# A change to a kernel

A Trainium2 kernel in raw Bass. Each change is traced through the code before it is run; then its result is given, and at the end why.

## The inputs

From the reference program:

~~~python
D_MODEL = 1024
BATCH = 1
SEQ = 1024
DEPTH = 1
HEAD_DIM = 64
Q_BLOCK = 128
EPS = 1e-6
A_HEADS = 8
A_W = A_HEADS * HEAD_DIM
B_HEADS = 8
B_W = B_HEADS * HEAD_DIM
B_Q_RANK = 256
B_KV_RANK = 128
IDX_HEADS = 8
IDX_DIM = 32
IDX_TOPK_MAX = 256
C_GROUPS = ((128, 1), (512, 4), (2048, 16))
C_HEADS_PER_GROUP = 4
C_HEADS = C_HEADS_PER_GROUP * len(C_GROUPS)
C_W = C_HEADS * HEAD_DIM
IN_WIDTHS = (A_W, A_W, A_W, A_HEADS, A_W,
             B_Q_RANK, B_KV_RANK, IDX_DIM, IDX_HEADS, B_W,
             C_W, C_W, C_W, C_W,
             D_MODEL, D_MODEL, D_MODEL)
D_IN = sum(IN_WIDTHS)
kernel_name = "hybrid_fox_dsa_dilated_gated"
F32 = jnp.float32
_drawn_inputs = setup_inputs
def setup_inputs(seed: int = 0) -> dict:
    key = jax.random.key(seed)
    ks = jax.random.split(key, 16)
    nrm = lambda k, shape, fan_in: jax.random.normal(k, shape, F32) * (fan_in ** -0.5)
    return {
        "x": jax.random.normal(ks[0], (BATCH, SEQ, D_MODEL), F32),
        "norm_g": 1.0 + 0.05 * jax.random.normal(ks[1], (DEPTH, D_MODEL), F32),
        "w_in": nrm(ks[2], (DEPTH, D_MODEL, D_IN), D_MODEL),
        "b_forget": 1.0 + 0.5 * jax.random.normal(ks[3], (DEPTH, A_HEADS), F32),
        "g_cq": 1.0 + 0.05 * jax.random.normal(ks[4], (DEPTH, B_Q_RANK), F32),
        "w_uq": nrm(ks[5], (DEPTH, B_Q_RANK, B_W), B_Q_RANK),
        "w_uq_idx": nrm(ks[6], (DEPTH, B_Q_RANK, IDX_HEADS * IDX_DIM), B_Q_RANK),
        "g_ckv": 1.0 + 0.05 * jax.random.normal(ks[7], (DEPTH, B_KV_RANK), F32),
        "w_ukv": nrm(ks[8], (DEPTH, B_KV_RANK, 2 * HEAD_DIM), B_KV_RANK),
        "w_a": nrm(ks[9], (DEPTH, A_W, D_MODEL), A_W),
        "w_b": nrm(ks[10], (DEPTH, B_W, D_MODEL), B_W),
        "w_c": nrm(ks[11], (DEPTH, C_W, D_MODEL), C_W),
        "w_o": nrm(ks[12], (DEPTH, D_MODEL, D_MODEL), D_MODEL),
        "final_g": 1.0 + 0.05 * jax.random.normal(ks[13], (D_MODEL,), F32),
    }
def setup_inputs(seed=0):
    import zlib
    import numpy as np
    out = dict(_drawn_inputs(seed))
    spreads = {}
    factors = {'g_ckv': 6.884}
    for name, (base, spread) in spreads.items():
        noise = np.random.default_rng([zlib.crc32(name.encode()), seed]).standard_normal(out[name].shape)
        drawn = base * np.exp(spread * noise) if base else spread * noise
        out[name] = __import__('jax').numpy.asarray(drawn.astype(out[name].dtype))
    for name, factor in factors.items():
        out[name] = (out[name] * factor).astype(out[name].dtype)
    return out
~~~

## The kernel

This version passes the check below. Parts that the changes do not touch are left out, as marked.

~~~python
from contextlib import ExitStack
import numpy as np
import concourse.bass as bass
from concourse import mybir
P = 128
D = 1024
T = 1024
KC = D // P
TB = T // P
HALF = 512
HD = 64
A_HEADS, B_HEADS, C_HEADS, IDX_HEADS = 8, 8, 12, 8
# ... lines 13 to 24 left out
COL, at = {}, 0
# ... lines 26 to 29 left out
F32, F32R, BF16 = mybir.dt.float32, mybir.dt.float32r, mybir.dt.bfloat16
ALU = mybir.AluOpType
ACTF = mybir.ActivationFunctionType
AX = mybir.AxisListType
# ... lines 34 to 46 stand in the diff
    def ring():
        count["ring"] += 1
        return use(2 + count["ring"] % 2)
    def nxt(name, n=1):
        count[name] += n
        return count[name] - n
    def step(kind, **kw):
        plan.append((kind, kw))
        return kw
# ... lines 56 to 59 left out
    def tile_pieces(kind, c, src, chunks=KC, **kw):
        u = [use(0), use(1)]
        tiles[kind, c] = u
        def read(th):
            name = kind[0] if kind[0] in "zgw" and len(kind) == 2 else kind
            if name == "z":
                step("z", c=c, u=u, th=th, zn=nxt("z"), **kw)
                if th:
                    for t in range(2):
                        step("z_split", c=c, th=t, zn=count["z"] - 2 + t, hs=nxt("hs"), br=kw["br"])
            else:
                step(name, c=c, u=u, th=th, **kw)
        for base in range(0, chunks, 4):
            nk = min(4, chunks - base)
            last = base + nk == chunks
            blocks.append(dict(kind=kind, nk=nk, c=c, base=base, last=last, done=u[1]))
            n = len(blocks) - 1
            for th in range(2):
                step("block", n=n, base=base, nk=nk, u=u[th], th=th, first=base == 0, last=last, src=src)
                if last:
                    later.append(lambda th=th: read(th))
                    if not defer[0]:
                        flush_later()
                yield
    def tile(*args, **kw):
        for _ in tile_pieces(*args, **kw):
            pass
    fill, owed = [], [0.0]
    def pump(pieces):
        owed[0] += pieces
        while owed[0] >= 1 and fill:
            owed[0] -= 1
            flush_later()
            try:
                next(fill[0])
            except StopIteration:
                fill.pop(0)
                owed[0] += 1
        if not fill:
            owed[0] = 0.0
    def flush():
        while fill:
            pump(1)
        flush_later()
# ... lines 104 to 110 stand in the diff
                units[s].update(S=nxt("S"), unit=nxt("unit"))
                units_seen.append(units[s])
                plan.append(("logits", units[s]))
# ... lines 114 to 125 stand in the diff
                x["groups"] = []
                for c0 in range(0, chunks, 4):
# ... lines 128 to 136 stand in the diff
        units, before = [], {}
        for ch in range(NCH[br]):
            def v_turns(ch=ch):
# ... lines 140 to 144 left out
            at = len(units)
            before.setdefault(at, []).append(v_turns)
            for hh in range(2):
                if br == "a":
                    def bcast(h=2 * ch + hh):
                        tiles["negc", h] = [ring(), ring()]
                        step("c_bcast", h=h, u=tiles["negc", h])
                    before.setdefault(max(0, len(units) - 1), []).append(bcast)
                for b in range(TB):
                    W = {0: P * min(b + 1, 2), 1: P * (b % 2 + 1), 2: P}[ch // 2] if br == "c" else P * (b + 1)
                    units.append(dict(br=br, ch=ch, hh=hh, b=b, W=W))
        softmax_run(units, before, 0.8)
# ... lines 157 to 162 stand in the diff
            share = []
# ... lines 164 to 172 stand in the diff
                yield from tile_pieces("g" + br, c + 1, "h", br=br)
            if br == "b" and c == KC - 2:
                step("m_split", chunks=range(4))
            yield from tile_pieces("w" + br, c, "y", chunks=n, br=br, gate=tiles["g" + br, c])
            if br == "b" and c == KC - 2:
                step("m_split", chunks=range(4, KC - 2))
    step("phase", name="x")
    for th in range(2):
# ... lines 181 to 212 left out
    for g in range(3):
        for half in range(2):
            step("stat_turn", g=g, half=half, use=ring())
    fill.append(merge("c"))
# ... lines 217 to 244 stand in the diff
    tiles, units = info["tiles"], info["units"]
    with ExitStack() as ctx:
        def sb(name, shape, dt=F32, es=ctx):
            return es.enter_context(nc.sbuf_tensor(name, shape, dt))
        def psum(name, cols):
            return ctx.enter_context(nc.psum_tensor(name, [P, cols], F32))
        def sem(name):
            return ctx.enter_context(nc.semaphore(name))
        hs = sb("hs", [P, 2, KC, T], F32R)
# ... lines 254 to 260 stand in the diff
        band = sb("band", [P, 2 * P])
        pairs = sb("pairs", [P, P])
        gn = sb("gn", [P, KC])
# ... lines 264 to 277 stand in the diff
                    sb(name + "_below", [P, int(kib * 256)], F32, es)
                return sb(name, shape, dt, es)
        xn, junk = at(0, "xn", [P, TB, D]), at(36, "junk", [P, D])
# ... lines 281 to 284 left out
        c_raw = [at(k, f"c_raw{n}", [P, T]) for n, k in enumerate((28, 32, 48))]
        c_tmp, small = at(40, "c_tmp", [P, 2, T]), at(86, "small", [P, T])
# ... lines 287 to 290 left out
        Y = {"c": at(0, "yc", [P, 6, T]), "a": at(0, "ya", [P, 4, T]), "b": at(64, "yb", [P, 4, T])}
        Q = {"c": [at(k, f"qc{k}", [P, T]) for k in (24, 36)], "a": [at(k, f"qa{k}", [P, T]) for k in (80, 16)]}
        K = {"c": [at(k, f"kc{k}", [P, T]) for k in (28, 40)], "a": [at(k, f"ka{k}", [P, T]) for k in (84, 20)]}
        V = {"c": [at(k, f"vc{k}", [P, TB, P]) for k in (32, 44)], "a": [at(k, f"va{k}", [P, TB, P]) for k in (88, 24)],
             "b": at(96, "vb", [P, TB, HD])}
        VT = {"c": at(48, "vtc", [P, T]), "a": at(92, "vta", [P, T])}
# ... lines 297 to 308 stand in the diff
        ms = at(56, "ms", [P, 2, T])
        mT = at(16, "mT", [P, KC, T])
        wo_hl = [at(64, "wo0", [P, 2, KC, HALF], F32R), at(16, "wo1", [P, 2, KC, HALF], F32R)]
# ... lines 312 to 314 left out
        bank = [psum(f"bank{i}", HALF) for i in range(4)]
# ... lines 316 to 322 left out
        consts_in, fg_in, xo_in = sem("consts_in"), sem("fg_in"), sem("xo_in")
        x_in = [sem(f"x_in{i}") for i in range(2)]
        m_stored, m_loaded = [sem(f"m_stored{i}") for i in range(2)], [sem(f"m_loaded{i}") for i in range(2)]
        pw_in = sem("pw_in")
        raw_in = [sem(f"raw_in{i}") for i in range(RAW)]
        w_high, w_low, w_used = sem("w_high"), sem("w_low"), sem("w_used")
        bank_full = [sem(f"bank_full{i}") for i in range(4)]
        bank_free = [sem(f"bank_free{i}") for i in range(4)]
        s_full, s_free, logit_ready = sem("s_full"), sem("s_free"), sem("logit_ready")
        high_ready, low_ready = sem("high_ready"), sem("low_ready")
        pool_consts, pool_causal, pool_srow = sem("pool_consts"), sem("pool_causal"), sem("pool_srow")
        ones_ready, ssq_ready, var_ready, sd_ready, xs_ready = (sem(n) for n in
            ("ones_ready", "ssq_ready", "var_ready", "sd_ready", "xs_ready"))
# ... lines 336 to 341 stand in the diff
        st_d, st_e, share_ready = sem("st_d"), sem("st_e"), sem("share_ready")
        z_tanh, z_mul, mixed = sem("z_tanh"), sem("z_mul"), sem("mixed")
        kv_in, qb_in = sem("kv_in"), [sem(f"qb_in{i}") for i in range(2)]
        bias_b = sem("bias_b")
        m_high, m_low, o_full, o_free, res_ready = (sem(n) for n in ("m_high", "m_low", "o_full", "o_free", "res_ready"))
        o_ssq, o_var, o_sd, out_ready, stored = (sem(n) for n in ("o_ssq", "o_var", "o_sd", "out_ready", "stored"))
        act_chain, dve_chain = sem("act_chain"), sem("dve_chain")
        ended = {e: sem(f"ended_{e}") for e in ("pe", "act", "dve", "pool")}
        def full(eng, u):
            eng.wait_ge(bank_full[u[0]], u[1] + 1)
        def freed(eng, u):
            eng.wait_ge(bank_free[u[0]], u[1] + 1)
        def claim(pe, u):
            if u[1]:
                pe.wait_ge(bank_free[u[0]], u[1])
# ... lines 357 to 371 left out
        for n, b in enumerate(blocks):
            rows = slice(b.get("base", 0) * P, (b.get("base", 0) + b["nk"]) * P)
# ... lines 374 to 376 left out
            if kind == "wo":
                src = [(None, w_o[0][c * P:(c + 1) * P, b["half"] * HALF:(b["half"] + 1) * HALF])]
            elif kind == "small":
                src = [(0, cols(w_in[0], COL["fa"], 32)), (32, cols(w_in[0], COL["widx"], 32)),
                       (64, cols(w_in[0], COL["kidx"], 32)), (96, cols(w_in[0], COL["kidx"], 32))]
            elif kind in ("wa", "wb", "wc"):
                src = [(0, cols({"wa": w_a, "wb": w_b, "wc": w_c}[kind][0], c * P))]
            else:
                src = [(0, cols(w_in[0], COL[kind] + (c if kind != "ckv" else 0) * P))]
            arrived[n % RAW] += 16 * len(src)
            loads.append((src, arrived[n % RAW]))
        def v_tokens(br, ch, t, b):
            g = ch // 2 if br == "c" else 0
            if g == 1:
                return t.rearrange("q (x r) -> q r x", r=4)[:, b // 2, (b % 2) * P:(b % 2 + 1) * P]
            return t[:, b * P:(b + 1) * P]
# ... lines 393 to 395 left out
        def logit_bias(u):
# ... lines 397 to 399 left out
                return score_of(u["b"])
            return bmc[:, u["hh"], 0:P] if u["ch"] // 2 == 2 else bmc[:, u["hh"], 2 * P - u["W"]:2 * P]
        def stats_of(u):
# ... lines 403 to 410 stand in the diff
        last_low = {"w" + br: max(z["hs"] for z in steps["z_split"] if z["br"] == br) + 1 for br in "cab"}
        split_of = {(z["br"], z["c"], z["th"]): z["hs"] for z in steps["z_split"]}
        mix_base = {"a": 0, "b": 2 * KC}
        b_low = max(r["hs"] for r in steps["rms_norm"]) + 2
        last_S, last_pv, last_unit = {}, {}, {}
        for u in units:
            last_S[u["br"], u["ch"]] = u["S"]
            last_pv[u["br"], u["ch"]] = u["pv"]
# ... lines 419 to 431 stand in the diff
            with nc.allow_non_contiguous_dma(reason="parameters, one value per partition"):
                sp.dma_start(gn[:], norm_g[0].rearrange("(k p) -> p k", p=P)).then_inc(consts_in, 16)
                sp.dma_start(gq[:, 0:2], g_cq[0].rearrange("(k p) -> p k", p=P)).then_inc(consts_in, 16)
# ... lines 435 to 457 left out
        def _(pool):
            g = nc.gpsimd
            chain = [0]
            def then(ins):
                chain[0] += 1
                ins.then_inc(pool_consts, 1)
                pool.wait_ge(pool_consts, chain[0])
# ... lines 465 to 488 left out
            for kind, a in plan:
# ... lines 490 to 514 left out
                elif kind == "rms_sum" and a["name"] == "cq":
                    pool.wait_ge(pw_high, 1)
                    for r in range(2):
                        ins = g.tensor_tensor(uq_hl[:, 1, :, :, r, :], uq_raw[:], uq_hl[:, 0, :, :, r, :].bitcast(F32),
                                          ALU.subtract)
                    ins.then_inc(pw_low, 1)
                    for r in range(4):
                        ins = g.tensor_tensor(ix_hl[:, 1, :, :, r, :], ix_raw[:], ix_hl[:, 0, :, :, r, :].bitcast(F32),
                                          ALU.subtract)
                    ins.then_inc(pw_low, 1)
                    for r, s in ((0, 0), (1, 0), (2, 1)):
                        ins = g.tensor_tensor(ukv_hl[:, 1, r, :], ukv_raw[:, s, :], ukv_hl[:, 0, r, :].bitcast(F32),
# ... lines 527 to 558 left out
        def _(pe):
# ... lines 560 to 564 left out
            for kind, a in plan:
# ... lines 566 to 617 left out
                elif kind == "b_k":
                    pe.wait_ge(pw_low, 3)
                    pe.wait_ge(low_ready, b_low)
                    for th, u in enumerate(a["u"]):
                        claim(pe, u)
                        ts = slice(th * HALF, (th + 1) * HALF)
# ... lines 624 to 633 left out
                elif kind in ("b_q", "i_q"):
                    w, u, th = (uq_hl if kind == "b_q" else ix_hl), a["u"], a["th"]
                    claim(pe, u)
                    ts = slice(th * HALF, (th + 1) * HALF)
# ... lines 638 to 653 left out
                elif kind == "v_turn":
# ... lines 655 to 657 left out
                    claim(pe, a["use"])
                    for j in range(4):
                        ins = pe.transpose(bank[a["use"][0]][:, j * P:(j + 1) * P],
# ... lines 661 to 671 stand in the diff
                    if br != "b" and a["b"] == 0 and a["hh"] == 0:
                        for w in "qk":
                            for u in tiles[w + br, a["ch"]]:
# ... lines 675 to 678 left out
                    if a["S"] >= 2:
                        pe.wait_ge(s_free, a["S"] - 1)
# ... lines 681 to 687 left out
                    else:
                        rows = slice(HD * a["hh"], HD * a["hh"] + HD)
# ... lines 690 to 706 left out
                elif kind == "turn":
                    pe.wait_ge(s_free, a["S"] + 1)
                    pr = PR[a["br"]][:, a["unit"] % 2]
                    for grp in a["groups"]:
# ... lines 711 to 714 left out
                        ins.then_inc(bank_full[grp["use"][0]], 1)
                elif kind == "pv":
# ... lines 717 to 724 left out
                        first = a["b"] // 2 * 2
                    for grp in a["groups"]:
                        for j in range(grp["nc"]):
# ... lines 728 to 743 stand in the diff
                        pe.wait_ge(s_free, units_c[-1]["S"] + 1)
                    for j in range(4):
                        b = 4 * a["half"] + j
                        ins = pe.transpose(bank[a["use"][0]][0:8, j * P:(j + 1) * P],
                                           stat[:, a["g"], b].rearrange("p a h -> p (a h)"), ident[:])
                    ins.then_inc(bank_full[a["use"][0]], 1)
                elif kind == "stat_back":
# ... lines 751 to 753 left out
                    for i in range(TB):
                        for g in range(3):
                            o = (i * 3 + g) * 8
# ... lines 757 to 776 stand in the diff
                    pe.wait_ge(s_free, a["S"])
                    for half in range(2):
                        if half == 0:
# ... lines 780 to 797 left out
        def _(act):
# ... lines 799 to 801 left out
            def then(ins):
                chain[0] += 1
                ins.then_inc(act_chain, 1)
                act.wait_ge(act_chain, chain[0])
            def split_high(upto):
                while done[0] < min(upto, len(blocks)):
# ... lines 808 to 811 left out
                    if b["kind"] == "wo":
                        dst = wo_hl[b["half"]][:, 0, b["c"], :]
                        src = w_raw[:, n % RAW].rearrange("p k c -> p (k c)")
                    else:
                        if n >= SPL:
                            block_done(act, n - SPL)
                        dst, src = w_hl[:, n % SPL, 0, 0:b["nk"], :], w_raw[:, n % RAW, 0:b["nk"], :]
                    A(dst, src, ACTF.Copy).then_inc(w_high, 1)
            k = 0
            for kind, a in plan:
# ... lines 822 to 870 left out
                elif kind == "rms_norm":
                    for c in range(a["n"]):
# ... lines 873 to 875 left out
                        for th in range(2):
                            ts = slice(th * HALF, (th + 1) * HALF)
                            A(dst[:, ts], c_raw[ch][:, ts], ACTF.Copy).then_inc(high_ready, 1)
                elif kind == "forget":
                    act.wait_ge(rms_y, 3)
                    act.wait_ge(consts_in, 64)
                    for u in tiles["small", 0]:
                        freed(act, u)
                    e = c_tmp[0:A_HEADS, 0, :]
# ... lines 885 to 890 stand in the diff
                elif kind == "b_k":
                    for th, u in enumerate(a["u"]):
                        full(act, u)
                        A(iq_st[:, 0, th * HALF:(th + 1) * HALF], bank[u[0]][:], ACTF.Copy).then_inc(high_ready, 1)
                elif kind == "b_v":
                    u = a["u"][0]
                    full(act, u)
                    A(v_st[:].rearrange("p b d -> p (b d)"), bank[u[0]][:], ACTF.Copy).then_inc(bank_free[u[0]], 1)
# ... lines 899 to 919 left out
                elif kind in ("qc", "qa", "kc", "ka", "vc", "va"):
# ... lines 921 to 927 left out
                    d, src = dst[:, th * HALF:(th + 1) * HALF], bank[th][:]
                    if br == "c" and a["c"] // 2 == 2:
                        d = dst[:].rearrange("p (c u) -> p u c", c=16)[:, 32 * th:32 * th + 32, :]
                        src = src.rearrange("p (u c) -> p u c", c=16)
# ... lines 932 to 956 left out
                elif kind == "exp":
                    act.wait_ge(logit_ready, a["unit"] + 1)
# ... lines 959 to 961 left out
                    A(PR[a["br"]][:, a["unit"] % 2, 0:a["W"]], slot[a["S"] % 2][:, 0:a["W"]], ACTF.Exp, bias=mx,
                      scale=-1.0, accum_out=dn).then_inc(s_free, 1)
                elif kind == "turn":
                    for grp in a["groups"]:
                        if grp["tp"] % 2 or a["br"] == "a":
                            full(act, grp["use"])
                            turned_room(act, grp)
# ... lines 969 to 995 stand in the diff
                    y, src = statT[:, g, :], bank[a["use"][0]][0:8, :]
                    if g == 0:
                        y = y[:, half * HALF:(half + 1) * HALF]
                    elif g == 1:
                        y = y.rearrange("q (x r) -> q r x", r=4)[:, 2 * half:2 * half + 2, :]
                        src = src.rearrange("q (r x) -> q r x", r=2)
                    else:
                        y = y.rearrange("q (u c) -> q c u", c=16)[:, 8 * half:8 * half + 8, :]
                        src = src.rearrange("q (c u) -> q c u", c=8)
                    A(y, src, ACTF.Copy).then_inc(bank_free[a["use"][0]], 1)
                elif kind == "stat_back":
                    full(act, a["use"])
                    A(natS[:].rearrange("p i g a h -> p (i g a h)"), bank[a["use"][0]][:, 0:TB * 24],
                      ACTF.Copy).then_inc(bank_free[a["use"][0]], 1)
                    act.wait_ge(st_d, 1)
# ... lines 1011 to 1018 stand in the diff
                    if c:
                        act.wait_ge(low_ready, split_of[br, c - 1, th] + 1)
                    A(tm[:, 2 * th, :], bank[th][:], ACTF.Tanh, scale=0.5).then_inc(z_tanh, 1)
                elif kind == "z_split":
                    th = a["th"]
                    act.wait_ge(z_mul, a["zn"] + 1)
                    A(YH[a["br"]][:, a["c"], th * HALF:(th + 1) * HALF], tm[:, 2 * th + 1, :], ACTF.Copy).then_inc(high_ready, 1)
                elif kind == "g":
                    br, c, th = a["br"], a["c"], a["th"]
                    full(act, a["u"][th])
                    if c < 2:
                        act.wait_ge(low_ready, last_low["w" + br])
# ... lines 1031 to 1054 left out
        def _(dve):
# ... lines 1056 to 1058 left out
            def then(ins):
                chain[0] += 1
                ins.then_inc(dve_chain, 1)
                dve.wait_ge(dve_chain, chain[0])
            def split_low(upto):
                while done[0] < min(upto, len(blocks)):
# ... lines 1065 to 1068 left out
                    if b["kind"] == "wo":
                        hi, lo = wo_hl[b["half"]][:, 0, b["c"], :], wo_hl[b["half"]][:, 1, b["c"], :]
                        src = w_raw[:, n % RAW].rearrange("p k c -> p (k c)")
                    else:
                        hi, lo = w_hl[:, n % SPL, 0, 0:b["nk"], :], w_hl[:, n % SPL, 1, 0:b["nk"], :]
                        src = w_raw[:, n % RAW, 0:b["nk"], :]
# ... lines 1075 to 1077 left out
            def select(us):
                credit[0] += us
                while at_round[0] < len(rounds):
# ... lines 1081 to 1090 left out
                    if r == ROUNDS - 1:
                        then(v.tensor_scalar(score_of(i), score_of(i), 0.66 * TAKEN, NEG, ALU.is_ge, ALU.mult))
                        dve.wait_ge(pool_srow, 1)
                        then(v.scalar_tensor_tensor(score_of(i), score_of(i), float(-P * i), srow[:, 0:P * (i + 1)],
# ... lines 1095 to 1100 stand in the diff
                                       ALU.subtract).then_inc(m_low, 1)
            rate = (0.0, 0.0)
            k = 0
            for kind, a in plan:
                if kind == "phase":
                    k += 1
                    if a["name"] == "b":
                        select(1e9)
                    if k > 1:
# ... lines 1110 to 1115 stand in the diff
                            v.tensor_scalar(rstd[:, 0, hb], ssq[:, hb], 1.0 / D, EPS, ALU.mult, ALU.add).then_inc(var_ready, 1)
                            dve.wait_ge(sd_ready, th + 1)
                            then(v.reciprocal(rstd[:, 2, hb], rstd[:, 1, hb]))
                            for i in range(4 * th, 4 * th + 4):
                                v.tensor_scalar(xn[:, i, :], xn[:, i, :], rstd[:, 2, i:i + 1], None,
                                                ALU.mult).then_inc(xs_ready, 1)
# ... lines 1122 to 1130 stand in the diff
                    dve.wait_ge(high_ready, a["hs"] + 1)
                    ts = slice(a["th"] * HALF, (a["th"] + 1) * HALF)
                    b = a["use"][0]
                    v.scalar_tensor_tensor(hs[:, 1, a["kc"], ts], bank[b][:], gn[:, a["kc"]:a["kc"] + 1],
                                           hs[:, 0, a["kc"], ts].bitcast(F32), ALU.mult,
                                           ALU.subtract).then_inc(low_ready, 1)
                    dve.wait_ge(low_ready, a["hs"] + 1)
                    dve.sem_inc(bank_free[b], 1)
# ... lines 1139 to 1154 left out
                elif kind == "rms_norm":
                    for c in range(a["n"]):
                        ch = a["first_chunk"] + c
                        v.scalar_tensor_tensor(c_raw[ch][:], c_raw[ch][:], gq[:, ch:ch + 1], c_tmp[:, 0, :], ALU.mult,
                                               ALU.mult).then_inc(rms_y, 1)
                    dve.wait_ge(rms_y, a["first_chunk"] + a["n"])
                    for c in range(a["n"]):
                        ch = a["first_chunk"] + c
                        hl = ckv_hl if ch == 2 else cq_hl[:, :, ch, :]
                        for th in range(2):
                            ts = slice(th * HALF, (th + 1) * HALF)
                            dve.wait_ge(high_ready, a["hs"] + 2 * c + th + 1)
                            low_of(hl[:, 1, ts], c_raw[ch][:, ts], hl[:, 0, ts])
                elif kind == "forget":
# ... lines 1169 to 1176 stand in the diff
                elif kind == "natural":
                    for half, u in enumerate(a["u"]):
                        full(dve, u)
                        v.tensor_copy(wnat[:, 4 * half:4 * half + 4, :],
                                      bank[u[0]][:].rearrange("p (j c) -> p j c", j=4)[:, :, 32:32 + IDX_HEADS]
                                      ).then_inc(bank_free[u[0]], 1)
                elif kind == "b_k":
                    for th, u in enumerate(a["u"]):
                        ts = slice(th * HALF, (th + 1) * HALF)
                        dve.wait_ge(high_ready, a["hs"] + th + 1)
# ... lines 1187 to 1190 left out
                elif kind in ("b_q", "i_q"):
# ... lines 1192 to 1195 left out
                    ts = slice(th * HALF, (th + 1) * HALF)
                    dve.wait_ge(high_ready, a["hs"] + 1)
                    for p0, p1 in spans:
                        ins = v.scalar_tensor_tensor(q_t[p0:p1, ts], bank[u[0]][p0:p1, :], scale,
# ... lines 1200 to 1216 left out
                elif kind == "logits":
                    dve.wait_ge(s_full, a["S"] + 1)
                    if a["br"] == "a" and a["b"] == 0:
                        for u in tiles["negc", 2 * a["ch"] + a["hh"]]:
                            freed(dve, u)
                    if a["br"] == "c":
                        dve.wait_ge(bm_ready, 2 * a["ch"] + a["hh"] + 1)
# ... lines 1224 to 1227 left out
                elif kind == "turn":
                    for grp in a["groups"]:
                        if grp["tp"] % 2 == 0 and a["br"] != "a":
                            full(dve, grp["use"])
                            turned_room(dve, grp)
                            b = grp["use"][0]
# ... lines 1234 to 1247 stand in the diff
                    dn = [natS[:, :, g, 1, :] for g in range(3)]
                    then(v.tensor_tensor(mxS[:], nm[0], nm[1], ALU.min))
                    then(v.tensor_tensor(mxS[:], mxS[:], nm[2], ALU.min))
                    for g in range(3):
                        ins = v.tensor_tensor(eS[:, g], mxS[:], nm[g], ALU.subtract)
# ... lines 1253 to 1255 left out
                        then(v.tensor_tensor(wS[:, g], eS[:, g], dn[g], ALU.mult))
                    then(v.tensor_tensor(wS[:, 0], wS[:, 0], wS[:, 1], ALU.add))
                    then(v.tensor_tensor(wS[:, 0], wS[:, 0], wS[:, 2], ALU.add))
# ... lines 1259 to 1268 stand in the diff
                    z = tm[:, 2 * th, :]
# ... lines 1270 to 1280 stand in the diff
                    ts = slice(th * HALF, (th + 1) * HALF)
                    dve.wait_ge(high_ready, a["hs"] + 1)
                    low_of(YL[br][:, c, ts], tm[:, 2 * th + 1, :], YH[br][:, c, ts])
                elif kind == "w":
                    br, c, th = a["br"], a["c"], a["th"]
                    ts = slice(th * HALF, (th + 1) * HALF)
# ... lines 1287 to 1325 left out
def kernel(**inputs):
# ... lines 1327 to 1332 left out
    for name in _INS:
        a = _np.ascontiguousarray(inputs[name])
        arrays[f"in_{name}_dram"] = a
        args.append(nc.dram_tensor(f"in_{name}_dram", a.shape, _mybir.dt.from_np(a.dtype), kind="ExternalInput").ap())
    for i, (shape, dtype) in enumerate(_OUTS):
        dt = _mybir.dt.from_np(_np.dtype(dtype))
        args.append(nc.dram_tensor(f"out_{i}_dram", shape, dt, kind="ExternalOutput").ap())
# ... lines 1340 to 1342 left out
~~~

## The check

Each version is built for the chip and then run in the instruction-level simulator with its race detector on. The run must end, and the outputs must be finite and agree with the reference within bounds. A version can fail by a data race, a semaphore race, a deadlock, NaN or inf, wrong values, a read of memory that it has not written, or a refusal by the build. The simulator fills memory that was never written with NaN and refuses most reads of bytes that still belong to an earlier tile.

## Change 1, to the kernel above

~~~diff
--- before.py
+++ after.py
@@ -34,13 +34,15 @@
 RAW = 3
 SPL = 3
 PTS = 4
+LOW = 32
+ROWS = LOW + C_HEADS
 NCH = {"a": 4, "b": 4, "c": 6}
 def c_slope(h):
     return float(np.float32(2.0 ** (-8.0 * (h + 1) / C_HEADS)))
 def build_plan():
     plan, uses, blocks = [], [0] * 4, []
-    count = {"ring": 0, "tp": 0, "hs": 0, "S": 0, "unit": 0, "stage": 0, "z": 0}
-    tiles, unit_of_tp, units_seen, y_turn_of = {}, [], [], []
+    count = {"ring": 0, "tp": 0, "hs": 0, "S": 0, "unit": 0, "z": 0}
+    tiles, unit_of_tp, units_seen = {}, [], []
     def use(b):
         uses[b] += 1
         return b, uses[b] - 1
@@ -104,7 +106,7 @@
     def softmax_run(units, before, rate):
         n = len(units)
         defer[0] = True
-        for s in range(n + 4):
+        for s in range(n + 3):
             for f in before.get(s, []):
                 f()
             if s < n:
@@ -114,12 +116,9 @@
             if 1 <= s <= n:
                 plan.append(("exp", units[s - 1]))
             pump(rate)
-            if 3 <= s <= n + 2:
-                x = units[s - 3]
-                if x["b"] % 4 == 0:
-                    count["stage"] += 1
-                x["pv"], x["stage"] = ring(), count["stage"] - 1
-                plan.append(("pv", x))
+            if s >= 3:
+                units[s - 3]["pv"] = ring()
+                plan.append(("pv", units[s - 3]))
             if 2 <= s <= n + 1:
                 x = units[s - 2]
                 chunks = x["W"] // P
@@ -128,9 +127,6 @@
                     x["groups"].append(dict(use=ring(), tp=nxt("tp"), c0=c0, nc=min(4, chunks - c0)))
                     unit_of_tp.append(x)
                 plan.append(("turn", x))
-            if s >= 4 and units[s - 4]["b"] % 4 == 3:
-                y_turn_of.append(ring())
-                step("y_turn", use=y_turn_of[-1], x=units[s - 4])
             flush_later()
         defer[0] = False
     def attend(br, after):
@@ -157,6 +153,9 @@
         flush()
     def qkv(br, ch):
         return [tile_pieces(w + br, ch, "h") for w in "qkv"]
+    def share_turns(br):
+        for half in range(2):
+            step("share_turn", br=br, half=half, use=ring(), hs=nxt("hs"))
     def merge(br):
         n = NCH[br]
         for c in range(n):
@@ -164,9 +163,9 @@
             pieces = tile_pieces("z" + br, c, "h", br=br, share=share)
             for k, _ in enumerate(pieces):
                 yield
-                if k == 1 and br == "c":
+                if k == 1:
                     share.extend([ring(), ring()])
-                    step("share", c=c, u=share)
+                    step("share", br=br, c=c, u=share)
         yield from tile_pieces("g" + br, 0, "h", br=br)
         for c in range(KC):
             if c + 1 < KC:
@@ -217,28 +216,30 @@
     pump(1)
     step("stat_back", use=ring())
     pump(1)
-    for half in range(2):
-        step("share_turn", half=half, use=ring())
+    share_turns("c")
     step("phase", name="c_merge")
     flush()
     step("phase", name="a")
     attend("a", lambda: [])
     step("phase", name="b")
+    share_turns("a")
     fill.append(merge("a"))
     pump(3)
     softmax_run([dict(br="b", ch=h // 2, hh=h % 2, b=b, W=(b + 1) * P, h=h)
                  for h in range(B_HEADS) for b in range(TB)], {}, 1.0)
     flush()
     step("phase", name="b_merge")
-    for _ in merge("b"):
-        pass
+    fill.append(merge("b"))
+    pump(2)
+    share_turns("b")
+    flush()
     step("phase", name="o")
     first_wo = len(blocks)
     for half in range(2):
         for cc in range(KC):
             blocks.append(dict(kind="wo", nk=4, c=cc, half=half))
     step("final", first=first_wo, uses=list(uses), S=count["S"])
-    return plan, blocks, dict(unit_of_tp=unit_of_tp, units=units_seen, y_turns=y_turn_of, tiles=tiles, first_wo=first_wo)
+    return plan, blocks, dict(unit_of_tp=unit_of_tp, units=units_seen, tiles=tiles, first_wo=first_wo)
 def hybrid_layer_kernel(nc, x, norm_g, w_in, b_forget, g_cq, w_uq, w_uq_idx, g_ckv, w_ukv, w_a, w_b, w_c, w_o, final_g,
                         out):
     plan, blocks, info = build_plan()
@@ -254,7 +255,8 @@
         w_raw = sb("w_raw", [P, RAW, 4, P])
         w_hl = sb("w_hl", [P, SPL, 2, 4, P], F32R)
         score = sb("score", [P, P * TB * (TB + 1) // 2])
-        cumT = sb("cumT", [A_HEADS, T])
+        rowsT = sb("rowsT", [ROWS, T], F32R)
+        sel = sb("sel", [ROWS, A_HEADS, HD], F32R)
         ident = sb("ident", [P, P])
         ident_b = sb("ident_b", [P, P], BF16)
         tri_b = sb("tri_b", [P, P], BF16)
@@ -264,14 +266,12 @@
         gq = sb("gq", [P, 3])
         bf = sb("bf", [A_HEADS, 1])
         wnat = sb("wnat", [P, TB, IDX_HEADS])
+        den = wnat
         top8 = sb("top8", [P, 8])
         stat = sb("stat", [P, 3, TB, 2, 4])
         nmax = sb("nmax", [P, 8])
-        den = sb("den", [P, 8])
-        rden = sb("rden", [P, 8])
         ssq = sb("ssq", [P, TB])
         rstd = sb("rstd", [P, 3, TB])
-        stage = sb("stage", [P, 2, 4, HD])
         def at(kib, name, shape, dt=F32):
             with ExitStack() as es:
                 if kib:
@@ -297,12 +297,12 @@
         PR = {"c": at(52, "pc", [P, 2, 2 * P]), "a": at(28, "pa", [P, 2, T]), "b": at(32, "pb", [P, 2, T])}
         PT = {"c": at(54, "ptc", [P, PTS, 4, P]), "a": at(36, "pta", [P, PTS, 4, P]), "b": at(40, "ptb", [P, PTS, 4, P])}
         bmc = at(62, "bmc", [P, 2, 2 * P])
-        negc, selA = at(44, "negc", [P, 2, T]), at(52, "selA", [A_HEADS, A_HEADS, P])
+        negc, selA = at(44, "negc", [P, 2, T]), at(52, "selA", [ROWS, A_HEADS, P], F32R)
         khb, qb, srow = at(80, "khb", [P, 2, T], F32R), at(88, "qb", [P, 2, T], F32R), at(76, "srow", [P, T])
         statT, natS = at(24, "statT", [8, 3, T]), at(36, "natS", [P, TB, 3, 2, 4])
         eS, wS, shareN = at(37, "eS", [P, 3, TB, 4]), at(38, "wS", [P, 3, TB, 4]), at(39, "shareN", [P, TB, 3, 4])
         mxS = at(40, "mxS", [P, TB, 4])
-        shareT, selC = at(64, "shareT", [C_HEADS, T]), at(68, "selC", [C_HEADS, C_HEADS, HD])
+        shareC, selC = at(64, "shareC", [ROWS, T], F32R), at(68, "selC", [ROWS, C_HEADS, HD], F32R)
         YH = {"c": at(0, "ych", [P, 6, T], F32R), "a": at(0, "yah", [P, 4, T], F32R), "b": at(64, "ybh", [P, 4, T], F32R)}
         YL = {"c": at(24, "ycl", [P, 6, T], F32R), "a": at(16, "yal", [P, 4, T], F32R), "b": at(0, "ybl", [P, 4, T], F32R)}
         tm = at(48, "tm", [P, 4, HALF])
@@ -336,6 +336,7 @@
         pw_high, pw_low = sem("pw_high"), sem("pw_low")
         rms_sq, rms_var, rms_sd, rms_y = sem("rms_sq"), sem("rms_var"), sem("rms_sd"), sem("rms_y")
         fg_l, cum_ready, kidx_high, kidx_low = sem("fg_l"), sem("cum_ready"), sem("kidx_high"), sem("kidx_low")
+        rows_zero, cum_high, cum_low = sem("rows_zero"), sem("cum_high"), sem("cum_low")
         kv_spilled, spilled = sem("kv_spilled"), sem("spilled")
         relu_used, score_done = sem("relu_used"), sem("score_done")
         bm_ready, sel_ready = sem("bm_ready"), sem("sel_ready")
@@ -403,8 +404,8 @@
             if u["br"] == "c":
                 h4 = 2 * (u["ch"] % 2) + u["hh"]
                 return stat[:, u["ch"] // 2, u["b"], 0, h4:h4 + 1], stat[:, u["ch"] // 2, u["b"], 1, h4:h4 + 1]
-            k = u["unit"] % 8
-            return nmax[:, k:k + 1], den[:, k:k + 1]
+            k, h = u["unit"] % 8, 2 * u["ch"] + u["hh"]
+            return nmax[:, k:k + 1], den[:, u["b"], h:h + 1]
         steps = {}
         for kind, a in plan:
             steps.setdefault(kind, []).append(a)
@@ -419,13 +420,11 @@
             last_unit[u["br"], 2 * u["ch"] + u["hh"]] = u["unit"]
         units_c = [u for u in units if u["br"] == "c"]
         stat_uses = [a["use"] for a in steps["stat_turn"]]
-        share_uses = [a["use"] for a in steps["share_turn"]]
+        share_uses = {br: [a["use"] for a in steps["share_turn"] if a["br"] == br] for br in "cab"}
+        shares = {"c": shareC, "a": rowsT, "b": rowsT}
         def turned_room(eng, grp):
             if grp["tp"] >= PTS:
                 full(eng, info["unit_of_tp"][grp["tp"] - PTS]["pv"])
-        def stage_room(eng, u):
-            if u["b"] % 4 == 0 and u["stage"] >= 2:
-                full(eng, info["y_turns"][u["stage"] - 2])
         block = ctx.enter_context(nc.Block())
         @block.sync
         def _(sp):
@@ -661,11 +660,11 @@
                                            v_tokens(br, a["ch"], VT[br][:], 4 * a["half"] + j), ident[:])
                     ins.then_inc(bank_full[a["use"][0]], 1)
                 elif kind == "c_bcast":
-                    pe.wait_ge(cum_ready, 1)
-                    pe.wait_ge(sel_ready, 2)
+                    pe.wait_ge(cum_low, 1)
+                    pe.wait_ge(sel_ready, 3)
                     for th, u in enumerate(a["u"]):
                         claim(pe, u)
-                        pe.matmul(bank[u[0]][:], selA[:, a["h"], :], cumT[:, th * HALF:(th + 1) * HALF],
+                        pe.matmul(bank[u[0]][:], selA[:, a["h"], :], rowsT[:, th * HALF:(th + 1) * HALF],
                                   start=True, stop=True).then_inc(bank_full[u[0]], 1)
                 elif kind == "logits":
                     br, W = a["br"], a["W"]
@@ -728,16 +727,9 @@
                             c = grp["c0"] + j
                             v = (V["b"][:, c, :] if a["br"] == "b" else
                                  V[a["br"]][a["ch"] % 2][:, first + c, HD * a["hh"]:HD * a["hh"] + HD])
-                            ins = pe.matmul(bank[a["pv"][0]][:, 0:HD], PT[a["br"]][:, grp["tp"] % PTS, j, :], v,
+                            ins = pe.matmul(bank[a["pv"][0]][0:HD, 0:P], v, PT[a["br"]][:, grp["tp"] % PTS, j, :],
                                             start=c == 0, stop=c == n - 1)
                     ins.then_inc(bank_full[a["pv"][0]], 1)
-                elif kind == "y_turn":
-                    x = a["x"]
-                    freed(pe, x["pv"])
-                    claim(pe, a["use"])
-                    for j in range(4):
-                        ins = pe.transpose(bank[a["use"][0]][0:HD, j * P:(j + 1) * P], stage[:, x["stage"] % 2, j, :], ident[:])
-                    ins.then_inc(bank_full[a["use"][0]], 1)
                 elif kind == "stat_turn":
                     claim(pe, a["use"])
                     if a["g"] == 0 and a["half"] == 0:
@@ -757,20 +749,24 @@
                             ins = pe.transpose(bank[a["use"][0]][:, o:o + 8], statT[:, g, i * P:(i + 1) * P], ident[0:8, 0:8])
                     ins.then_inc(bank_full[a["use"][0]], 1)
                 elif kind == "share_turn":
-                    pe.wait_ge(share_ready, 1)
+                    n = C_HEADS if a["br"] == "c" else A_HEADS
+                    pe.wait_ge(share_ready, 1 + "cab".index(a["br"]))
                     claim(pe, a["use"])
                     for j in range(4):
-                        ins = pe.transpose(bank[a["use"][0]][0:C_HEADS, j * P:(j + 1) * P],
-                                           shareN[:, 4 * a["half"] + j].rearrange("p g h -> p (g h)"), ident[:])
+                        i = 4 * a["half"] + j
+                        src = (shareN[:, i].rearrange("p g h -> p (g h)") if a["br"] == "c" else
+                               den[:, i, :])
+                        ins = pe.transpose(bank[a["use"][0]][0:n, j * P:(j + 1) * P], src, ident[:])
                     ins.then_inc(bank_full[a["use"][0]], 1)
                 elif kind == "share":
-                    for u in share_uses:
+                    z = a["br"]
+                    for u in share_uses[z]:
                         freed(pe, u)
-                    pe.wait_ge(sel_ready, 1)
+                    pe.wait_ge(sel_ready, 2 if z == "c" else 1)
                     for th, u in enumerate(a["u"]):
                         claim(pe, u)
-                        pe.matmul(bank[u[0]][:], selC[:, 2 * a["c"]:2 * a["c"] + 2, :].rearrange("p h d -> p (h d)"),
-                                  shareT[:, th * HALF:(th + 1) * HALF], start=True, stop=True).then_inc(bank_full[u[0]], 1)
+                        pe.matmul(bank[u[0]][:], (selC if z == "c" else sel)[:, 2 * a["c"]:2 * a["c"] + 2, :].rearrange("p h d -> p (h d)"),
+                                  shares[z][:, th * HALF:(th + 1) * HALF], start=True, stop=True).then_inc(bank_full[u[0]], 1)
                 elif kind == "final":
                     for b in range(4):
                         pe.wait_ge(bank_free[b], a["uses"][b])
@@ -885,6 +881,9 @@
                     then(A(e, small[0:A_HEADS, :], ACTF.Abs, bias=bf[:]))
                     then(A(e, e, ACTF.Exp, scale=-1.0))
                     A(e, e, ACTF.Ln, bias=1.0).then_inc(fg_l, 1)
+                    act.wait_ge(cum_ready, 1)
+                    act.wait_ge(rows_zero, 1)
+                    A(rowsT[0:A_HEADS, :], c_raw[0][0:A_HEADS, :], ACTF.Copy).then_inc(cum_high, 1)
                     A(kidx_hl[0:32, :], small[64:96, :], ACTF.Copy)
                     A(kidx_hl[32:64, :], small[64:96, :], ACTF.Copy)
                     A(kidx_hl[64:128, :], small[64:128, :], ACTF.Copy).then_inc(kidx_high, 1)
@@ -969,27 +968,17 @@
                             b = grp["use"][0]
                             A(PT[a["br"]][:, grp["tp"] % PTS, 0:grp["nc"], :].rearrange("p c q -> p (c q)"),
                               bank[b][:, 0:grp["nc"] * P], ACTF.Copy).then_inc(bank_free[b], 1)
-                elif kind == "pv" and a["br"] == "c":
+                elif kind == "pv":
+                    br, ch, b = a["br"], a["ch"], a["b"]
                     full(act, a["pv"])
-                    stage_room(act, a)
-                    b = a["pv"][0]
-                    A(stage[:, a["stage"] % 2, a["b"] % 4, :], bank[b][:, 0:HD], ACTF.Copy).then_inc(bank_free[b], 1)
-                elif kind == "y_turn":
-                    x = a["x"]
-                    br, ch, b0 = x["br"], x["ch"], x["b"] - 3
-                    full(act, a["use"])
-                    y = Y[br][HD * x["hh"]:HD * x["hh"] + HD, ch, :]
-                    src = bank[a["use"][0]][0:HD, :]
-                    g = ch // 2 if br == "c" else 0
-                    if g == 0:
-                        y = y[:, b0 * P:(b0 + 4) * P]
-                    elif g == 1:
-                        y = y.rearrange("q (x r) -> q r x", r=4)[:, b0 // 2:b0 // 2 + 2, :]
-                        src = src.rearrange("q (r x) -> q r x", r=2)
+                    y = Y[br][HD * a["hh"]:HD * a["hh"] + HD, ch, :]
+                    src = bank[a["pv"][0]][0:HD, 0:P]
+                    if br == "c" and ch // 2 == 2:
+                        y = y.rearrange("q (u c) -> q c u", c=16)[:, 2 * b:2 * b + 2, :]
+                        src = src.rearrange("q (c u) -> q c u", c=2)
                     else:
-                        y = y.rearrange("q (u c) -> q c u", c=16)[:, 2 * b0:2 * b0 + 8, :]
-                        src = src.rearrange("q (c u) -> q c u", c=8)
-                    A(y, src, ACTF.Copy).then_inc(bank_free[a["use"][0]], 1)
+                        y = v_tokens(br, ch, y, b)
+                    A(y, src, ACTF.Copy).then_inc(bank_free[a["pv"][0]], 1)
                 elif kind == "stat_turn":
                     full(act, a["use"])
                     g, half = a["g"], a["half"]
@@ -1011,8 +1000,10 @@
                     A(eS[:], eS[:], ACTF.Exp).then_inc(st_e, 1)
                 elif kind == "share_turn":
                     full(act, a["use"])
-                    A(shareT[:, a["half"] * HALF:(a["half"] + 1) * HALF], bank[a["use"][0]][0:C_HEADS, :],
-                      ACTF.Copy).then_inc(bank_free[a["use"][0]], 1)
+                    act.wait_ge(rows_zero, 2 if a["br"] == "c" else 1)
+                    n = C_HEADS if a["br"] == "c" else A_HEADS
+                    A(shares[a["br"]][0:n, a["half"] * HALF:(a["half"] + 1) * HALF], bank[a["use"][0]][0:n, :],
+                      ACTF.Copy).then_inc(high_ready, 1)
                 elif kind == "z":
                     br, c, th = a["br"], a["c"], a["th"]
                     full(act, a["u"][th])
@@ -1095,6 +1086,14 @@
                                                     ALU.add, ALU.add))
             def low_of(dst, src, hi):
                 v.tensor_tensor(dst, src, hi.bitcast(F32), ALU.subtract).then_inc(low_ready, 1)
+            def zero_rows(rows):
+                v.tensor_scalar(rows[:].rearrange("p (i t) -> p i t", t=P), ident[0:ROWS, :].unsqueeze(1).to_broadcast(
+                    [ROWS, TB, P]), 0.0, None, ALU.mult).then_inc(rows_zero, 1)
+            def spread(to, heads):
+                d = to.shape[2]
+                then(v.tensor_copy(to[:], ident[0:ROWS, 0:heads].unsqueeze(2).to_broadcast([ROWS, heads, d])))
+                v.tensor_copy(to[LOW:LOW + heads], ident[LOW:LOW + heads, LOW:LOW + heads].unsqueeze(2).to_broadcast(
+                    [heads, heads, d])).then_inc(sel_ready, 1)
             def m_split_low(cc):
                 dve.wait_ge(m_high, cc + 1)
                 v.scalar_tensor_tensor(hs[:, 1, cc, :], mT[:, cc, :], 0.25, hs[:, 0, cc, :].bitcast(F32), ALU.mult,
@@ -1110,6 +1109,9 @@
                         phase_end(dve, "dve", k - 1)
                     if a["name"] == "x":
                         v.memset(ones[:], 1.0).then_inc(ones_ready, 1)
+                        dve.wait_ge(pool_consts, 2)
+                        zero_rows(rowsT)
+                        spread(sel, A_HEADS)
                         for th in range(2):
                             hb = slice(4 * th, 4 * th + 4)
                             dve.wait_ge(ssq_ready, th + 1)
@@ -1122,9 +1124,10 @@
                         dve.wait_ge(consts_in, 64)
                     rate = SELECT_US.get(a["name"], (0.0, 0.0))
                     if a["name"] == "a":
-                        dve.wait_ge(pool_consts, 2)
-                        v.tensor_copy(selA[:], ident[0:A_HEADS, 0:A_HEADS].unsqueeze(2).to_broadcast([A_HEADS, A_HEADS, P])
-                                      ).then_inc(sel_ready, 1)
+                        spread(selA, A_HEADS)
+                    if a["name"] == "c_stats":
+                        zero_rows(shareC)
+                        spread(selC, C_HEADS)
                     if a["name"] == "b":
                         dve.wait_ge(pool_consts, 18)
                 elif kind == "x_turn":
@@ -1169,8 +1172,11 @@
                     mn = c_tmp[0:A_HEADS, 1, :]
                     then(v.tensor_scalar(mn, small[0:A_HEADS, :], bf[:], 0.0, ALU.add, ALU.min))
                     dve.wait_ge(fg_l, 1)
-                    v.tensor_tensor_scan(cumT[:], mn, c_tmp[0:A_HEADS, 0, :], 0.0, ALU.add,
+                    v.tensor_tensor_scan(c_raw[0][0:A_HEADS, :], mn, c_tmp[0:A_HEADS, 0, :], 0.0, ALU.add,
                                          ALU.subtract).then_inc(cum_ready, 1)
+                    dve.wait_ge(cum_high, 1)
+                    v.tensor_tensor(rowsT[LOW:LOW + A_HEADS, :], c_raw[0][0:A_HEADS, :], rowsT[0:A_HEADS, :].bitcast(F32),
+                                    ALU.subtract).then_inc(cum_low, 1)
                     dve.wait_ge(kidx_high, 1)
                     v.tensor_tensor(kidx_hl[64:128, :], small[64:128, :], kidx_hl[64:128, :].bitcast(F32),
                                     ALU.subtract).then_inc(kidx_low, 1)
@@ -1234,14 +1240,6 @@
                             v.tensor_copy(PT[a["br"]][:, grp["tp"] % PTS, 0:grp["nc"], :].rearrange("p c q -> p (c q)"),
                                           bank[b][:, 0:grp["nc"] * P]).then_inc(bank_free[b], 1)
                     select(rate[1])
-                elif kind == "pv" and a["br"] != "c":
-                    r = a["unit"] % 8
-                    then(v.reciprocal(rden[:, r:r + 1], den[:, r:r + 1]))
-                    full(dve, a["pv"])
-                    stage_room(dve, a)
-                    b = a["pv"][0]
-                    v.tensor_scalar(stage[:, a["stage"] % 2, a["b"] % 4, :], bank[b][:, 0:HD], rden[:, r:r + 1], None,
-                                    ALU.mult).then_inc(bank_free[b], 1)
                 elif kind == "stat_back":
                     freed(dve, a["use"])
                     nm = [natS[:, :, g, 0, :] for g in range(3)]
@@ -1259,10 +1257,17 @@
                     then(v.reciprocal(wS[:, 1], wS[:, 0]))
                     for g in range(3):
                         then(v.tensor_tensor(shareN[:, :, g, :], eS[:, g], wS[:, 1], ALU.mult))
-                    v.tensor_copy(selC[:], ident[0:C_HEADS, 0:C_HEADS].unsqueeze(2).to_broadcast([C_HEADS, C_HEADS, HD])
-                                  ).then_inc(sel_ready, 1)
-                    dve.wait_ge(sel_ready, 1)
                     dve.sem_inc(share_ready, 1)
+                elif kind == "share_turn":
+                    br, u = a["br"], a["use"]
+                    n, rows, ts = C_HEADS if br == "c" else A_HEADS, shares[br], slice(a["half"] * HALF, (a["half"] + 1) * HALF)
+                    if br != "c" and a["half"] == 0:
+                        dve.wait_ge(s_free, last_S[br, NCH[br] - 1] + 1)
+                        v.reciprocal(den[:], den[:]).then_inc(share_ready, 1)
+                    dve.wait_ge(high_ready, a["hs"] + 1)
+                    low_of(rows[LOW:LOW + n, ts], bank[u[0]][0:n, :], rows[0:n, ts])
+                    dve.wait_ge(low_ready, a["hs"] + 1)
+                    dve.sem_inc(bank_free[u[0]], 1)
                 elif kind == "z":
                     br, c, th = a["br"], a["c"], a["th"]
                     ts = slice(th * HALF, (th + 1) * HALF)
@@ -1270,11 +1275,10 @@
                     dve.wait_ge(z_tanh, a["zn"] + 1)
                     v.scalar_tensor_tensor(z, z, 1.0, bank[th][:], ALU.add, ALU.mult).then_inc(bank_free[th], 1)
                     freed(dve, a["u"][th])
-                    if br == "c":
-                        sh = a["share"][th]
-                        full(dve, sh)
-                        then(v.tensor_tensor(z, z, bank[sh[0]][:], ALU.mult))
-                        dve.sem_inc(bank_free[sh[0]], 1)
+                    sh = a["share"][th]
+                    full(dve, sh)
+                    then(v.tensor_tensor(z, z, bank[sh[0]][:], ALU.mult))
+                    dve.sem_inc(bank_free[sh[0]], 1)
                     v.tensor_tensor(tm[:, 2 * th + 1, :], z, Y[br][:, c, ts], ALU.mult).then_inc(z_mul, 1)
                 elif kind == "z_split":
                     br, c, th = a["br"], a["c"], a["th"]
~~~

### Trace

1. Hunks in order.
 - Constants: LOW=32, ROWS=44. The `stage` count and `y_turn_of` go.
 - `softmax_run`: n+3 slots; `pv` takes one `ring()`; `y_turn` goes.
 - `merge`: `share` (two ring banks) for every branch. `share_turns(br)` is added before or inside each merge.
 - Buffers: `cumT`, `stage`, `den`, `rden` go; `rowsT`, `sel` are added; `den = wnat`. `selA`, `selC`, `shareC` become 44-row F32R.
 - Semaphores `rows_zero`, `cum_high`, `cum_low` are added. `stats_of` indexes `den[:, b, h]`.
 - PE: `c_bcast` multiplies F32R rows; `pv` writes `[0:HD, 0:P]`; `share_turn` and `share` serve all branches.
 - ACT: high copy of the cumulative rows, `pv` for all branches straight into `Y`, high part of the shares.
 - DVE: `zero_rows`, `spread`, low parts, a reciprocal of `den`, and `z` multiplies by `share` for all branches.

2. Space. `cumT` (4096 B) is replaced by `rowsT` (4096 B), and `stage` (2·4·64·4 = 2048 B) by `sel` (8·64·4 = 2048 B). Two 32 B buffers disappear, so the total does not grow. `shareC` fills 64 to 68 KiB and `selC` fills 68 to 71, as before.

3. Are all 44 rows of the F32R operands written? `zero_rows(rowsT)` covers 0..43 from `ident[0:ROWS]` times 0. `spread` first writes `to[:]`, waits through `then`, then rewrites rows 32.. with the matching identity block. Row 32+h therefore selects head h, and unused rows hold zeros. The value is high + low.

4. `sel_ready` values. Phase x gives 1 (`sel`), c_stats gives 2 (`selC`), a gives 3 (`selA`). PE waits for 2 for branch c, 3 in `c_bcast` and 1 in the other shares. All increments come from DVE in that order. `rows_zero` reaches 1 and then 2, matching ACT's waits.

5. Partition legality. The low part reads partitions 0..7 or 0..11 and writes from 32. The two inputs start in the same quadrant, and only one comes from PSUM. In the new `pv`, `v` is [128, 64] stationary and `PT` is [128, 128] moving, so the output is 64×128, inside one bank. It reproduces the transposed layout that `y_turn` used to give.

6. `den` between a and b. DVE waits `s_free >= last_S["a", 3] + 1` and then takes the reciprocal. PE transposes `den` for both halves before b's first logits. ACT's first b `exp` waits `logit_ready`, which depends on those logits, and MATMULs complete in program order. The overwrite of `den` is ordered behind the transposes.

7. Ring banks in merge a: can a `share` hold banks 2 and 3 while softmax b wants them? The old code issued `share` only for c, which is flushed in c_merge with no softmax around it. Now `if k == 1:` applies to a, and `fill.append(merge("a"))` feeds `softmax_run(..., 1.0)`.

 Each z tile has four pieces: base 0 th 0 and 1 (k=0,1), base 4 th 0 and 1 (k=2,3). The generator yields before the test, so `share` is emitted at the next resume, just ahead of the k=2 block.

8. First trip, c=0. `pump(3)` runs k=0, k=1, then `share` plus k=2. `defer[0]` is False there, so `flush_later()` puts z th 0 in the plan immediately. Slot 0 emits logits 0 and the k=3 block, and its closing flush emits z th 1. The first softmax ring use is the `turn` at slot 2. This trip works.

9. Second trip, c=1. Slot 1's pump gives k=0 and slot 2's gives k=1. Slot 3's resumes, takes two `ring()` uses, and issues `share` and the k=2 block. With `defer[0]` True the z th 0 read goes into `later`. Slot 3 in plan order is: logits 3, exp 2, share(c=1), block k=2, `pv` unit 0, `turn` unit 1, then the closing `flush_later()` with z th 0.

10. Banks. `ring()` alternates. If share[0] is (X, m) and share[1] is on the other bank, the next call, for `pv` unit 0, gives (X, m+1). `claim` waits `bank_free[X] >= m+1`, so all m+1 earlier uses must be freed, share[0] included. The claim inside PE's `pv` is in left-out lines; the printed ring users that write a bank all claim, and the use counts are built for it.

11. Who frees share[0]? Only DVE's z th 0: `full(dve, sh)`, the multiply, then `dve.sem_inc(bank_free[sh[0]], 1)`. Before that it waits `z_tanh >= zn + 1`, which ACT's z th 0 raises.

12. Can ACT reach z th 0? ACT walks the same plan, and `pv` unit 0 comes first: the new branch `elif kind == "pv":` does `full(act, a["pv"])` for every branch. PE raises that fill only after the `pv` matmul, which waits for share[0]'s bank. The cycle is: PE pv 0 waits for DVE z th 0; DVE z th 0 waits for ACT's tanh; ACT's tanh stands behind ACT's `pv` 0; that waits for PE pv 0.

13. Could something emit z th 0 earlier? `pump` calls `flush_later()` before `next(fill[0])`, so it flushes only reads left by earlier pieces. With rate 1.0 there is one `next` per slot. The next flush is at the end of the slot, after `pv` and `turn`. No later step can help, since each engine runs its stream in order.

 Moreover, `turn` unit 1 needs the other bank, held by share[1]. That is freed only by z th 1, whose k=3 block stands in slot 4 behind this turn on PE. This is a second cycle of the same kind, independent of the ACT branch.

14. Merge b for comparison: k=0, k=1 by `pump(2)`, then `share_turns("b")`, then `flush()` with `defer` False. z th 0 follows the share with no other ring use between, so that ordering holds. Merge c is the same.

15. Weighing. Zero rows, selectors, `den` reuse and space all close. The ring-bank cycle at slot 3 of softmax b does not depend on timing: it follows from the plan order. Nothing earlier was found to produce a race or a bad value. The forecast is that the kernel will stop there with PE, ACT and DVE waiting on one another.

Verdict before the run: it deadlocks (chance of passing: 5 in 100).

### Result

The version deadlocked.

~~~text
DeadlockException: Deadlock detected!
simulate(): machine quiescent with 11 timeline(s) still parked — deadlock:
  Core 0: ACT waits for PE, PE waits for ACT.
  Core 0: ACT is stuck at I-12576 (Activation, kernel.py:981): bank_full2 (Sem118) is 232 and must be >= 233. PE I-6893 (Matmult, kernel.py:730) would add 1, but PE is stuck at it; 86 more instructions would add to it.
  Core 0: PE is stuck at I-6893 (Matmult, kernel.py:730): bank_free2 (Sem122) is 231 and must be >= 232. ACT I-12576 (Activation, kernel.py:981) would add 1, but ACT is stuck at it; 87 more instructions would add to it.
  Core 0: SP is stuck at I-313 (DMACopy, kernel.py:451): w_low (Sem114) is 118 and must be >= 119. DVE I-15844 (TensorTensor, kernel.py:1066) would add 1, but comes 18 instructions after I-15817, where DVE is stuck; 73 more instructions would add to it.
  Core 0: PL is stuck at I-645 (DMACopy, kernel.py:541): s_full (Sem124) is 212 and must be >= 216. PE I-6902 (Matmult, kernel.py:686) would add 1, but comes 7 instructions after I-6893, where PE is stuck; 59 more instructions would add to it.
  Core 0: DVE is stuck at I-15817 (TensorScalarPtr, kernel.py:1276): z_tanh (Sem159) is 14 and must be >= 15. ACT I-12582 (Activation, kernel.py:1012) would add 1, but comes 4 instructions after I-12576, where ACT is stuck; 13 more instructions would add to it.
~~~

## Trying a fix

Steps 7 to 13 found this. At 730 PE lacks `bank_free2` 232; at 981 ACT lacks `bank_full2` 233; at 1276 DVE lacks `z_tanh` 15, branch a's third z. Both share banks must be released before any later `ring()` user, including `turn`.

~~~diff
--- before.py
+++ after.py
@@ -163,5 +163,8 @@
             pieces = tile_pieces("z" + br, c, "h", br=br, share=share)
             for k, _ in enumerate(pieces):
-                yield
+                if k == 3:
+                    flush_later()
+                if k != 2:
+                    yield
                 if k == 1:
                     share.extend([ring(), ring()])
~~~

One resume now plans `share`, blocks k=2 and k=3, and both z reads before `pv` and `turn`, so DVE frees both banks first. Branches b and c still get their share after `share_turns`. No counter, semaphore or buffer changes. What remains is a fault that the stop hid in the rest of b or in `b_merge`, or a wait in the left-out weight-split lines; both look unlikely. Chance of passing: 86 in 100.

The patched version passed the check.

The run confirms that planning both blocks, `flush_later()` and so both z reads before `pv` and `turn` breaks the cycle; the patched version was not run on a chip. This cures the fault. The demand that both banks be released before any later `ring()` user was stricter than needed: a later user waits only for its own bank, here `pv` for share[0]'s bank and `turn` for share[1]'s. `share` still takes two banks at once, for every branch as the change intended. Given up is the spacing: blocks k=2 and k=3 of a z tile now fall in one resume, and both z reads stand ahead of that slot's `pv` and `turn`.

## Why change 1 failed

From the code: each engine follows the plan in order, so the step that empties a PSUM ring bank must not need work that stands, on any engine, behind the next claim of that bank or behind a wait for what that claim fills. Planning the emptying step ahead of the claim ensures this; the change put `pv` between `share` and the deferred z read that ACT and DVE both serve. Before the change `share` was issued for branch c alone, whose merge is flushed with no softmax between, so no other ring user could come ahead of its z reads.

A chip would hang too (not run): these are real semaphore waits, and the Trainium skill, in "Debugging Trainium Hangs", lists an unsatisfiable set of waits as a cause of kernel hangs.

The trace in hindsight. The forecast of a deadlock was right. Steps 9 to 12 decided it, and they hold, with X as bank 2 and m as 231.

Step 10 rested on left-out lines for the claim in PE's `pv`; the message's wait on bank_free2 settles that. The second cycle of step 13, on the other bank through `turn` of unit 1, also rests on a claim in left-out lines and was not reached in the failing run. The patched version does not have it, since both z reads now stand ahead of that `turn`. The closed doubts on rows, selectors and `den` are supported by the patched version, which keeps those lines.

To carry over. When a step that fills a rotating PSUM bank is moved into interleaved work, write out the plan order for a middle trip and check that the step which frees the bank, with all that it waits for, stands on no engine behind the next claim of that bank or behind a wait for that claim's result. Emitting it before that claim is the plain way to get this. Look especially for readers that are deferred while the writer is not.
